# A change to a kernel

A Trainium2 kernel in Tile. Each change is traced through the code before it is run; then its result is given, and at the end why.

## The inputs

From the reference program:

~~~python
D_MODEL = 1024
BATCH = 1
SEQ = 256
DEPTH = 2
CTX_LEN = 256
GRID_W = 64
CONV_DIM = 512
CONV_K = 31
NA_HEADS = 8
HEAD_DIM = 64
NA_DIM = NA_HEADS * HEAD_DIM
NA_KH_MAX = 8
NA_KW = 16
ROPE_THETA = 10000.0
FFN_DIM = 2816
FFN_CONV_K = 3
N_BRANCH = 2
EPS = 1e-6
GLU_END = 2 * CONV_DIM
QKV_END = GLU_END + 3 * NA_DIM
IN_DIM = QKV_END + N_BRANCH * D_MODEL
kernel_name = "hybrid_conformer_natten_dit_trunk"
_drawn_inputs = setup_inputs
def setup_inputs(seed: int = 0) -> dict:
    key = jax.random.key(seed)
    ks = jax.random.split(key, 24)
    n = jax.random.normal
    f32 = jnp.float32
    D = D_MODEL
    return {
        "x": n(ks[0], (BATCH, SEQ, D), f32),
        "c": n(ks[1], (BATCH, D), f32),
        "ctx": n(ks[2], (BATCH, CTX_LEN, D), f32),
        "c_ctx": n(ks[3], (D,), f32),
        "w_ada": n(ks[4], (DEPTH, D, 6 * D), f32) * (0.5 * D ** -0.5),
        "b_ada": n(ks[5], (DEPTH, 6 * D), f32) * 0.02,
        "norm1_g": 1.0 + 0.02 * n(ks[6], (DEPTH, D), f32),
        "w_in": n(ks[7], (DEPTH, D, IN_DIM), f32) * D ** -0.5,
        "conv_dw": n(ks[8], (DEPTH, CONV_K, CONV_DIM), f32) * CONV_K ** -0.5,
        "conv_dw_b": n(ks[9], (DEPTH, CONV_DIM), f32) * 0.02,
        "conv_ln_g": 1.0 + 0.02 * n(ks[10], (DEPTH, CONV_DIM), f32),
        "conv_ln_b": n(ks[11], (DEPTH, CONV_DIM), f32) * 0.02,
        "w_conv_out": n(ks[12], (DEPTH, CONV_DIM, D), f32) * CONV_DIM ** -0.5,
        "na_rpb": n(ks[13], (DEPTH, NA_HEADS, 2 * NA_KH_MAX - 1, 2 * NA_KW - 1), f32) * 0.1,
        "w_na_out": n(ks[14], (DEPTH, NA_DIM, D), f32) * NA_DIM ** -0.5,
        "w_out": n(ks[15], (DEPTH, D, D), f32) * D ** -0.5,
        "norm2_g": 1.0 + 0.02 * n(ks[16], (DEPTH, D), f32),
        "w_up": n(ks[17], (DEPTH, D, 2 * FFN_DIM), f32) * D ** -0.5,
        "ffn_dw": n(ks[18], (DEPTH, FFN_CONV_K, 2 * FFN_DIM), f32) * FFN_CONV_K ** -0.5,
        "ffn_dw_b": n(ks[19], (DEPTH, 2 * FFN_DIM), f32) * 0.02,
        "w_down": n(ks[20], (DEPTH, FFN_DIM, D), f32) * FFN_DIM ** -0.5,
        "final_norm_g": 1.0 + 0.02 * n(ks[21], (D,), f32),
    }
def setup_inputs(seed=0):
    import zlib
    import numpy as np
    out = dict(_drawn_inputs(seed))
    spreads = {}
    factors = {'norm1_g': 8.0,
     'conv_dw_b': 8.0,
     'conv_ln_g': 8.0,
     'conv_ln_b': 8.0,
     'na_rpb': 8.0,
     'norm2_g': 6.84,
     'ffn_dw_b': 7.105,
     'final_norm_g': 2.748}
    for name, (base, spread) in spreads.items():
        noise = np.random.default_rng([zlib.crc32(name.encode()), seed]).standard_normal(out[name].shape)
        drawn = base * np.exp(spread * noise) if base else spread * noise
        out[name] = jnp.asarray(drawn.astype(out[name].dtype))
    for name, factor in factors.items():
        out[name] = (out[name] * factor).astype(out[name].dtype)
    return out
~~~

## The kernel

This version passes the check below.

~~~python
from contextlib import ExitStack
import concourse.bass as bass
import concourse.tile as tile
from concourse import mybir
from concourse._compat import with_exitstack
from concourse.masks import make_identity
F32 = mybir.dt.float32
F32R = mybir.dt.float32r
AF = mybir.ActivationFunctionType
ALU = mybir.AluOpType
AX = mybir.AxisListType
P = 128
D = 1024
KD = D // P
DEPTH = 2
S = 256
GW = 64
HEADS = 8
HD = 64
CONV = 512
KC = CONV // P
TAPS = 31
PAD = TAPS // 2
FFN = 2816
KF = FFN // P
EPS = 1e-6
MASKED = -1.0e30
UW = 1024
LAT, CTX = slice(0, S), slice(S, 2 * S)
N1G, DW, DWB, LNG, LNB, N2G, FDW, FDB, BADA, NPAR = 0, 8, 132, 136, 140, 144, 152, 284, 328, 376
U_GLU0, U_V, U_IN, U_BR, U_WO, U_UP, U_DN = 0, 2, 6, 36, 44, 52, 96
NU = 118
T_GLU, T_Q, T_K, T_GATE = 0, 6, 10, 14
SWAP16 = [(i + 16) % 32 for i in range(32)]
@with_exitstack
def trunk(ctx: ExitStack, tc: tile.TileContext, xt, cvec, wall, wada, params, bias_t, rope_t, out):
    nc = tc.nc
    pe, act, dve, pool, sp = nc.tensor, nc.scalar, nc.vector, nc.gpsimd, nc.sync
    PS = bass.MemoryType.PSUM
    cp = ctx.enter_context(tc.tile_pool(name="const", bufs=1))
    xp = ctx.enter_context(tc.tile_pool(name="x", bufs=1))
    wp = ctx.enter_context(tc.tile_pool(name="w", bufs=1))
    hp = ctx.enter_context(tc.tile_pool(name="h", bufs=1))
    tp = ctx.enter_context(tc.tile_pool(name="tmp", bufs=1))
    psp = ctx.enter_context(tc.tile_pool(name="ps", bufs=1, space=PS))
    uid = [0]
    def nm(s):
        uid[0] += 1
        return f"{s}_{uid[0]}"
    BANKS = {"main": 4, "sc": 2, "pt": 1, "po": 1}
    def psum(tag="main"):
        return psp.tile([P, 512], F32, tag=tag, bufs=BANKS[tag], name=nm(tag))
    def tmp(w=512):
        return tp.tile([P, w], F32, tag="t", bufs=5, name=nm("t"))
    def small(shape, tag, bufs=2):
        return tp.tile(shape, F32, tag=tag, bufs=bufs, name=nm(tag))
    def sl(w, i):
        return w[:, i * P : (i + 1) * P]
    side = []
    def add_side(gen):
        side.append(gen)
    def slot():
        for g in list(side):
            try:
                next(g)
            except StopIteration:
                side.remove(g)
    def whole(g):
        while True:
            try:
                next(g)
            except StopIteration as e:
                return e.value
    def finish(g):
        for _ in g:
            pass
        if g in side:
            side.remove(g)
    cv = cp.tile([P, KD, 2], F32, name="cv")
    sp.dma_start(cv, cvec)
    par = cp.tile([P, DEPTH * NPAR + KD], F32, name="par")
    sp.dma_start(par, params)
    ident = cp.tile([P, P], F32, name="ident")
    make_identity(nc, ident)
    ones = cp.tile([P, P], F32, name="ones")
    dve.memset(ones, 1.0 / CONV)
    mhalf = cp.tile([P, 4], F32, name="mhalf")
    dve.memset(mhalf, -0.5)
    sil = cp.tile([P, KD, 32], F32, name="sil")
    dve.memset(sil, 0.0)
    act.activation(sil[:, :, 0:2], cv, AF.Silu)
    def pr(l, off, n):
        return par[:, l * NPAR + off : l * NPAR + off + n]
    def raw_unit(src):
        r = wp.tile([P, UW], F32, tag="raw", bufs=4, name=nm("raw"))
        sp.dma_start(r, src)
        return r
    lo_turn = [0, (0, 1)]
    def wunit(l, u):
        r = raw_unit(wall[l, u])
        hi = wp.tile([P, UW], F32R, tag="whi", bufs=4, name=nm("whi"))
        lo = wp.tile([P, UW], F32R, tag="wlo", bufs=4, name=nm("wlo"))
        act.copy(hi, r)
        lo_turn[0] += 1
        e = (dve, pool)[lo_turn[1][lo_turn[0] % len(lo_turn[1])]]
        e.tensor_tensor(lo, r, hi.bitcast(F32), ALU.subtract)
        return hi, lo
    def cols(w, i):
        return sl(w[0], i), sl(w[1], i)
    def mm3(ps, w, xh, xl, start, stop):
        pe.matmul(ps, w[0], xh, start=start, stop=False)
        pe.matmul(ps, w[0], xl, start=False, stop=False)
        pe.matmul(ps, w[1], xh, start=False, stop=stop)
    def group(ps, ws, xh, xl, c, half=True):
        n = len(ws)
        for k in range(n):
            mm3(ps[:, c], ws[k], xh[k][:, c], xl[k][:, c], k == 0, k == n - 1)
            if half and k == n // 2 - 1 and c.stop - c.start > S:
                slot()
        if half:
            slot()
        return ps
    def unit8(l, u):
        w = wunit(l, u)
        return [cols(w, i) for i in range(KD)]
    mods = [cp.tile([P, 6 * KD, 2], F32, name=f"mod{l}") for l in range(DEPTH)]
    def ada_products(l, j, bank):
        ps = psum(bank)
        for u in range(2):
            r = raw_unit(wada[l, 2 * j + u])
            for g in range(4):
                pe.matmul(
                    ps[32 * g : 32 * g + 32, :S], sil[:, 4 * u + g, :], r[:, g * S : (g + 1) * S],
                    start=u == 0, stop=u == 1,
                )
        ev = tp.tile([P, S], F32, tag="ev", bufs=2, name=nm("ev"))
        act.copy(ev, ps[:, :S])
        return ev
    def ada_sums(l, j, ev):
        n = slice(j, j + 9, 8) if l == 0 and j < 8 else slice(2 * j, 2 * j + 2)
        pt = psum("pt")
        for i in range(2):
            pe.transpose(sl(pt, i), sl(ev, i), ident)
        m = mods[l][:, n, :]
        dve.tensor_reduce(m, pt[:, :S].rearrange("p (i g s) -> p i s g", i=2, g=4)[:, :, 0:2, :], AX.X, ALU.add)
        b = par[:, l * NPAR + BADA : l * NPAR + BADA + 6 * KD][:, n].unsqueeze(2).to_broadcast([P, 2, 2])
        dve.tensor_tensor(m, m, b, ALU.add)
    def ada_all(chunks):
        late = None
        for l, j in chunks:
            ev = ada_products(l, j, "sc")
            if late:
                ada_sums(*late)
            late = (l, j, ev)
            yield
            yield
        yield
        ada_sums(*late)
    def ada_now(j):
        ev = ada_products(0, j, "po")
        yield
        ada_sums(0, j, ev)
        gain(0, 1, N1G, j)
    def mod2(l, part, k):
        return mods[l][:, part * KD + k, :]
    def mod(l, part, k, s):
        return mod2(l, part, k)[:, s : s + 1]
    gains = {}
    def gain(l, part, off, k):
        if (l, part) not in gains:
            gains[l, part] = cp.tile([P, KD, 2], F32, name=f"gain{l}_{part}")
        a = gains[l, part][:, k, :]
        g = pr(l, off + k, 1).to_broadcast([P, 2])
        dve.scalar_tensor_tensor(a, mod2(l, part, k), 1.0, g, ALU.add, ALU.mult)
    x = [xp.tile([P, 2 * S], F32, name=f"x{k}") for k in range(KD)]
    class SumSq:
        def __init__(self, T, e=pool):
            self.T, self.n, self.e = T, 0, e
            self.acc = tp.tile([P, 512], F32, tag="acc", bufs=2, name=nm("acc"))
        def add(self, src, last=False):
            T = self.T
            if self.n == 0:
                act.activation(self.acc[:, :T], src, AF.Square)
            else:
                q = tmp()
                act.activation(q[:, :T], src, AF.Square)
                e = dve if last else self.e
                e.tensor_tensor(self.acc[:, :T], self.acc[:, :T], q[:, :T], ALU.add)
            self.n += 1
    def rstd(acc, T, n, bank):
        nt = T // P
        pt = psum("pt")
        for t in range(nt):
            pe.transpose(sl(pt, t), sl(acc, t), ident)
        red = small([P, nt], "red")
        dve.tensor_reduce(red, pt[:, :T].rearrange("p (t k) -> p t k", t=nt), AX.X, ALU.add)
        dve.tensor_scalar(red, red, 1.0 / n, EPS, ALU.mult, ALU.add)
        rs = small([P, nt], "rs")
        pool.tensor_tensor(rs, red, mhalf[:, :nt], ALU.pow)
        yield
        rb = tmp()
        dve.tensor_copy(
            rb[:, :T].rearrange("p (t k) -> p t k", t=nt), rs.unsqueeze(2).to_broadcast([P, nt, P])
        )
        pb = psum(bank)
        for t in range(nt):
            pe.transpose(sl(pb, t), sl(rb, t), ident)
        return pb
    def h_tiles():
        return [[hp.tile([P, 512], F32R, tag=f"h{i}{k}", name=nm("h")) for k in range(KD)] for i in range(2)]
    def modulated(l, pb, scale, shift, k, h, streams):
        c = slice(streams[0] * S, (streams[-1] + 1) * S)
        T = c.stop - c.start
        hi, lo = h[0][k], h[1][k]
        y = tmp()
        dve.tensor_tensor(y[:, c], x[k][:, c], pb[:, :T], ALU.mult)
        f = tmp()
        for s in streams:
            cs = slice(s * S, (s + 1) * S)
            a, b = gains[l, scale][:, k, s : s + 1], mod(l, shift, k, s)
            act.activation(hi[:, cs], y[:, cs], AF.Identity, bias=b, scale=a)
            dve.tensor_scalar(f[:, cs], y[:, cs], a, b, ALU.mult, ALU.add)
        e = pool if k % 2 else dve
        e.tensor_tensor(lo[:, c], f[:, c], hi[:, c].bitcast(F32), ALU.subtract)
    def norm(l, acc, T, scale, shift, goff, h, streams):
        pb = yield from rstd(acc, T, D, "po")
        for k in range(KD):
            if streams[0] == 0:
                gain(l, scale, goff, k)
        for k in range(KD):
            modulated(l, pb, scale, shift, k, h, streams)
            if k % 2:
                yield
    class Attention:
        def __init__(self, l, eb, T, V, oh, ol):
            self.l, self.eb, self.T, self.V, self.oh, self.ol = l, eb, T, V, oh, ol
            self.todo, self.soft, self.pv = [], [], []
        def pair(self, j, qs, ks, bt):
            po = []
            lat, cx = [None, None], [None, None]
            for i in range(2):
                for qt in range(2):
                    self.todo.append((j, i, qt, qs, ks, bt, po, lat))
            if self.T > S:
                for i in range(2):
                    self.todo.append((j, i, None, qs, ks, bt, po, cx))
        def busy(self):
            return self.todo or self.soft or self.pv
        def run(self):
            while True:
                self.step()
                yield
        def step(self):
            for e in self.soft + self.pv:
                e[0] += 1
            if self.pv and self.pv[0][0] >= 1:
                self.pv.pop(0)[1]()
            if self.soft and self.soft[0][0] >= 2:
                self.turn(*self.soft.pop(0)[1:])
            if self.todo:
                it = self.todo.pop(0)
                (self.scores if it[2] is not None else self.ctx_scores)(it)
        def scores(self, it):
            j, i, qt, qs, ks, bt, po, pts = it
            c = slice(qt * P, (qt + 1) * P)
            ps = psum("sc")
            pe.matmul(ps, qs[:, i, c], ks[:, 0, i, :], start=True, stop=False)
            pe.matmul(ps, qs[:, i, c], ks[:, 1, i, :], start=False, stop=True)
            dve.tensor_tensor(ps[:, :S], ps[:, :S], bt[:, i, qt, :], ALU.add)
            mx = small([P, 1], "mx")
            dve.tensor_reduce(mx, ps, AX.X, ALU.max, negate=True)
            pp = self.eb.tile([P, 512], F32, tag="pp", bufs=2, name=nm("pp"))
            sm = small([P, 1], "sm")
            act.activation(pp, ps, AF.Exp, bias=mx, accum_out=sm)
            ri = small([P, 1], "ri")
            dve.reciprocal(ri, sm)
            dve.tensor_scalar_mul(pp, pp, ri)
            self.soft.append([0, it, pp])
        def ctx_scores(self, it):
            j, i, qt, qs, ks, bt, po, pts = it
            ps = psum("sc")
            for q in range(2):
                c = slice(S + q * P, S + (q + 1) * P)
                o = ps[:, q * S : (q + 1) * S]
                pe.matmul(o, qs[:, i, c], ks[:, 0, i, CTX], start=True, stop=False)
                pe.matmul(o, qs[:, i, c], ks[:, 1, i, CTX], start=False, stop=True)
            mx = small([P, 2], "mx2")
            dve.tensor_reduce(mx, ps.rearrange("p (q k) -> p q k", q=2), AX.X, ALU.max, negate=True)
            pp = self.eb.tile([P, 512], F32, tag="pp", bufs=2, name=nm("pp"))
            sm = small([P, 2], "sm2")
            for q in range(2):
                c = slice(q * S, (q + 1) * S)
                act.activation(pp[:, c], ps[:, c], AF.Exp, bias=mx[:, q : q + 1], accum_out=sm[:, q : q + 1])
            ri = small([P, 2], "ri2")
            dve.reciprocal(ri, sm)
            for q in range(2):
                c = slice(q * S, (q + 1) * S)
                dve.tensor_scalar_mul(pp[:, c], pp[:, c], ri[:, q : q + 1])
            self.soft.append([0, it, pp])
        def turn(self, it, pp):
            j, i, qt, qs, ks, bt, po, pts = it
            pt = psum("pt")
            if pts[i] is None:
                pts[i] = self.eb.tile([P, 4, S], F32, tag="pT", bufs=2, name=nm("pT"))
            if qt is not None:
                for kt in range(4):
                    pe.transpose(sl(pt, kt), sl(pp, kt), ident)
                act.copy(pts[i][:, :, qt * P : (qt + 1) * P], pt.rearrange("p (k q) -> p k q", k=4))
                if qt == 1 and i == 1:
                    self.pv.append([0, lambda: self.values(j, po, pts, LAT, range(4))])
            else:
                for q in range(2):
                    for kt in range(2):
                        pe.transpose(pt[:, kt * S + q * P : kt * S + (q + 1) * P], sl(pp, 2 * q + kt), ident)
                act.copy(pts[i][:, 0:2, :], pt.rearrange("p (k q) -> p k q", k=2))
                if i == 1:
                    self.pv.append([0, lambda: self.values(j, po, pts, CTX, range(2, 4))])
        def values(self, j, po, pts, c, kts):
            if not po:
                po.append(psum("po"))
            po = po[0]
            for kt in kts:
                for i in range(2):
                    h = 2 * j + i
                    pe.matmul(
                        po[i * HD : (i + 1) * HD, c], self.V[kt][:, h * HD : (h + 1) * HD],
                        pts[i][:, kt - kts[0], :], start=kt == kts[0], stop=kt == kts[-1],
                    )
            if c.stop == self.T:
                c = slice(0, self.T)
                act.copy(self.oh[j][:, c], po[:, c])
                dve.tensor_tensor(self.ol[j][:, c], po[:, c], self.oh[j][:, c].bitcast(F32), ALU.subtract)
    ss0 = SumSq(2 * S, dve)
    for k in range(KD):
        sp.dma_start(x[k], xt[k])
        ss0.add(x[k], k == KD - 1)
    h1 = h_tiles()
    ss = None
    for l in range(DEPTH):
        last = l == DEPTH - 1
        NS = 1 if last else 2
        T = NS * S
        ALL = slice(0, T)
        with ExitStack() as e1a:
            ea = e1a.enter_context(tc.tile_pool(name=f"ea{l}", bufs=1))
            cb = [ea.tile([P, NS, S], F32, name=f"cb{l}_{j}") for j in range(KC)]
            oh = [ea.tile([P, T], F32R, name=f"oh{l}_{j}") for j in range(4)]
            ol = [ea.tile([P, T], F32R, name=f"ol{l}_{j}") for j in range(4)]
            rope = ea.tile([P, 4, S], F32, name=f"rope{l}")
            us = [ea.tile([P, NS, S + 2 * PAD], F32, name=f"u{l}_{i}") for i in range(2)]
            for u in us:
                pool.memset(u, 0.0)
            gates = []
            def new_gate(pool_, n):
                g = pool_.tile([P, T], F32, name=f"g{l}_{n}")
                gates.append(g)
                return g
            taps = []
            def conv_tap(j, t):
                w = par[:, l * NPAR + DW + j * TAPS + t : l * NPAR + DW + j * TAPS + t + 1]
                src = us[j % 2][:, :, t : t + S]
                if t == 0:
                    dve.tensor_scalar(cb[j], src, w, pr(l, DWB + j, 1), ALU.mult, ALU.add)
                else:
                    dve.scalar_tensor_tensor(cb[j], src, w, cb[j], ALU.mult, ALU.add)
            def conv_run(n):
                while True:
                    for _ in range(n):
                        if taps:
                            conv_tap(*taps.pop(0))
                    yield
            def glu(j, pa, pg):
                while taps and taps[0][0] <= j - 2:
                    conv_tap(*taps.pop(0))
                sg = tmp()
                act.activation(sg[:, :T], pg[:, :T], AF.Sigmoid)
                dve.tensor_tensor(
                    us[j % 2][:, :, PAD : PAD + S],
                    pa[:, :T].rearrange("p (s t) -> p s t", s=NS),
                    sg[:, :T].rearrange("p (s t) -> p s t", s=NS), ALU.mult,
                )
                taps.extend((j, t) for t in range(TAPS))
            def in_group(t, c, tag="main"):
                return group(psum(tag), unit8(l, U_IN + t), *h1, c)
            def glu_groups(j):
                pa = in_group(T_GLU + 2 * (j - 1), ALL)
                pg = in_group(T_GLU + 2 * (j - 1) + 1, ALL)
                glu(j, pa, pg)
            def gate(pool_, n):
                ps = in_group(T_GATE + n, ALL)
                act.activation(new_gate(pool_, n), ps[:, :T], AF.Sigmoid)
            with ExitStack() as e1b:
                eb = e1b.enter_context(tc.tile_pool(name=f"eb{l}", bufs=1))
                V = [eb.tile([P, CONV], F32, name=f"V{l}_{t}") for t in range(4)]
                att = Attention(l, eb, T, V, oh, ol)
                def v_tile(pv, w, k, toks):
                    i = k % 2
                    for t in toks:
                        c = slice(t * P, (t + 1) * P)
                        b = slice(i * 512, (i + 1) * 512)
                        pe.matmul(pv[t], h1[0][k][:, c], w[0][:, b], start=k == 0, stop=False)
                        pe.matmul(pv[t], h1[1][k][:, c], w[0][:, b], start=False, stop=False)
                        pe.matmul(pv[t], h1[0][k][:, c], w[1][:, b], start=False, stop=k == KD - 1)
                if l == 0:
                    pg0 = [psum("sc") for _ in range(2)]
                    pv = [psum() for _ in range(4)]
                    nxt = ada_now(0)
                    next(nxt)
                    ps = whole(rstd(ss0.acc, 2 * S, D, "po"))
                    pb = tp.tile([P, 512], F32, tag="acc", bufs=2, name="rstd0")
                    act.copy(pb, ps)
                    finish(nxt)
                    wg = wv = None
                    for k in range(KD):
                        if k % 2 == 0:
                            wv = wunit(l, U_V + k // 2)
                        modulated(0, pb, 1, 0, k, h1, (0, 1))
                        if k + 1 < KD:
                            nxt = ada_now(k + 1)
                            next(nxt)
                        v_tile(pv, wv, k, range(4))
                        if k % 4 == 0:
                            wg = wunit(l, U_GLU0 + k // 4)
                        if k + 1 < KD:
                            finish(nxt)
                        for i in range(2):
                            mm3(pg0[i], cols(wg, 4 * i + k % 4), h1[0][k], h1[1][k], k == 0, k == KD - 1)
                    sp.dma_start(rope, rope_t)
                    glu(0, *pg0)
                else:
                    sp.dma_start(rope, rope_t)
                    pg0 = [psum("sc") for _ in range(2)]
                    for uu in range(2):
                        wg = wunit(l, U_GLU0 + uu)
                        for i in range(2):
                            for kk in range(4):
                                k = 4 * uu + kk
                                mm3(pg0[i][:, ALL], cols(wg, 4 * i + kk), h1[0][k][:, ALL], h1[1][k][:, ALL], k == 0, k == KD - 1)
                            slot()
                    glu(0, *pg0)
                    glu_groups(1)
                lo_turn[1] = (1,)
                conv = conv_run(3)
                add_side(conv)
                def qk(j):
                    bt = eb.tile([P, 2, 2, S], F32, tag="bias", bufs=2, name=nm("bias"))
                    sp.dma_start(bt, bias_t[l, j])
                    for what in range(2):
                        w = T if what == 0 else 2 * S
                        ps = in_group((T_Q, T_K)[what] + j, slice(0, w))
                        r1, r2 = tmp(), tmp()
                        dve.tensor_tensor(r1[:, LAT], ps[:, LAT], rope[:, 2 * what, :], ALU.mult)
                        dve.stream_shuffle(r2[:, LAT], ps[:, LAT], SWAP16)
                        dve.tensor_tensor(r2[:, LAT], r2[:, LAT], rope[:, 2 * what + 1, :], ALU.mult)
                        dve.tensor_tensor(r1[:, LAT], r1[:, LAT], r2[:, LAT], ALU.add)
                        f = eb.tile([P, 2, 512], F32R, tag="qk", name=nm("qk"))
                        act.copy(f[:, 0, LAT], r1[:, LAT])
                        dve.tensor_tensor(f[:, 1, LAT], r1[:, LAT], f[:, 0, LAT].bitcast(F32), ALU.subtract)
                        if w > S:
                            sc = HD ** -0.5 if what == 0 else 1.0
                            act.activation(f[:, 0, CTX], ps[:, CTX], AF.Identity, scale=sc)
                            dve.scalar_tensor_tensor(
                                f[:, 1, CTX], ps[:, CTX], sc, f[:, 0, CTX].bitcast(F32), ALU.mult, ALU.subtract
                            )
                        fb = f.bitcast(F32)
                        a, b = slice(0, HD), slice(HD, P)
                        while att.todo:
                            att.step()
                        if what == 0:
                            qs = eb.tile([P, 2, T], F32R, tag="qs", name=nm("qs"))
                            q = qs.bitcast(F32)
                            sp.dma_start(q[a, 0, :], fb[a, 0, :w])
                            sp.dma_start(q[b, 0, :], fb[a, 1, :w])
                            sp.dma_start(q[a, 1, :], fb[b, 1, :w])
                            sp.dma_start(q[b, 1, :], fb[b, 0, :w])
                        else:
                            ks = eb.tile([P, 2, 2, 2 * S], F32R, tag="ks", name=nm("ks"))
                            kk = ks.bitcast(F32)
                            for d in (a, b):
                                sp.dma_start(kk[d, :, 0, :], fb[a, :, :w])
                                sp.dma_start(kk[d, :, 1, :], fb[b, :, :w])
                    att.pair(j, qs, ks, bt)
                if l == 0:
                    for t in range(4):
                        act.copy(V[t], pv[t])
                    qk(0)
                    arun = att.run()
                    add_side(arun)
                    for j in range(1, 4):
                        glu_groups(j)
                        qk(j)
                else:
                    wvs = [wunit(l, U_V + uu) for uu in range(4)]
                    for half in range(2):
                        pv = {t: psum() for t in (2 * half, 2 * half + 1)}
                        for k in range(KD):
                            v_tile(pv, wvs[k // 2], k, pv)
                            if k % 2:
                                slot()
                        for t, p in pv.items():
                            act.copy(V[t], p)
                    qk(0)
                    arun = att.run()
                    add_side(arun)
                    for j in range(1, 4):
                        if j < 3:
                            glu_groups(j + 1)
                        qk(j)
                n = 0
                while att.busy() and n < 6:
                    gate(ea, n)
                    n += 1
                while att.busy():
                    slot()
                side.remove(arun)
            with ExitStack() as e1c:
                ec = e1c.enter_context(tc.tile_pool(name=f"ec{l}", bufs=1))
                if l == 0:
                    g1 = ada_all([(0, j) for j in range(8, 20)])
                    add_side(g1)
                sh_ = [ec.tile([P, T], F32R, name=f"sh{l}_{j}") for j in range(KC)]
                sl_ = [ec.tile([P, T], F32R, name=f"sl{l}_{j}") for j in range(KC)]
                def layer_norm():
                    flat = [c.rearrange("p s t -> p (s t)") for c in cb]
                    sm = tp.tile([P, 512], F32, tag="acc", bufs=2, name=nm("acc"))
                    while taps and taps[0][0] < KC - 1:
                        yield
                    pool.tensor_tensor(sm[:, :T], flat[0], flat[1], ALU.add)
                    pool.tensor_tensor(sm[:, :T], sm[:, :T], flat[2], ALU.add)
                    while taps:
                        yield
                    dve.tensor_tensor(sm[:, :T], sm[:, :T], flat[3], ALU.add)
                    yield
                    pm = psum("po")
                    pe.matmul(pm[:, :T], ones, sm[:, :T], start=True, stop=True)
                    s2 = SumSq(T)
                    for j in range(KC):
                        dve.tensor_tensor(flat[j], flat[j], pm[:, :T], ALU.subtract)
                        s2.add(flat[j], j == KC - 1)
                    yield
                    yield
                    pb = yield from rstd(s2.acc, T, CONV, "po")
                    for j in range(KC):
                        dve.tensor_tensor(flat[j], flat[j], pb[:, :T], ALU.mult)
                        act.activation(flat[j], flat[j], AF.Silu, bias=pr(l, LNB + j, 1), scale=pr(l, LNG + j, 1))
                        act.copy(sh_[j], flat[j])
                        dve.tensor_tensor(sl_[j], flat[j], sh_[j].bitcast(F32), ALU.subtract)
                        yield
                ln = layer_norm()
                add_side(ln)
                for n in range(n, 2 * KD):
                    lo_turn[1] = (1,) if taps else (0,)
                    gate(ec, n)
                while taps:
                    slot()
                side.remove(conv)
                z = h_tiles()
                ahead = []
                def attention_part(n):
                    w = unit8(l, U_BR + n)
                    ahead.append((w, group(psum(), w[KC:], oh, ol, ALL)))
                for n in range(2):
                    attention_part(n)
                finish(ln)
                for n in range(KD):
                    if n + 2 < KD:
                        attention_part(n + 2)
                    w, pa = ahead[n]
                    pc = group(psum("po"), w[:KC], sh_, sl_, ALL)
                    ta, tb = tmp(), tmp()
                    dve.tensor_tensor(ta[:, :T], pa[:, :T], gates[KD + n], ALU.mult)
                    dve.tensor_tensor(tb[:, :T], pc[:, :T], gates[n], ALU.mult)
                    dve.tensor_tensor(ta[:, :T], ta[:, :T], tb[:, :T], ALU.add)
                    act.copy(z[0][n][:, :T], ta[:, :T])
                    dve.tensor_tensor(z[1][n][:, :T], ta[:, :T], z[0][n][:, :T].bitcast(F32), ALU.subtract)
                if l == 0:
                    finish(g1)
                lo_turn[1] = (0, 1)
                def residual(ss_, ps, part, n, s, off):
                    c = slice(s * S, (s + 1) * S)
                    dve.scalar_tensor_tensor(x[n][:, c], ps[:, off : off + S], mod(l, part, n, s), x[n][:, c], ALU.mult, ALU.add)
                    ss_.add(x[n][:, c], n == KD - 1)
                h2 = z
                sss = []
                for s in range(NS):
                    ss_ = SumSq(S)
                    sss.append(ss_)
                    for n in range(KD):
                        ps = group(psum(), unit8(l, U_WO + n), *z, slice(s * S, (s + 1) * S))
                        residual(ss_, ps, 2, n, s, s * S)
                    if s == 0 and not last:
                        nl = norm(l, ss_.acc, S, 4, 3, N2G, h2, (0,))
                        add_side(nl)
        with ExitStack() as e2:
            ef = e2.enter_context(tc.tile_pool(name=f"ef{l}", bufs=1))
            if not last:
                finish(nl)
                nl = norm(l, sss[1].acc, S, 4, 3, N2G, h2, (1,))
                add_side(nl)
            else:
                nl = norm(l, sss[0].acc, S, 4, 3, N2G, h2, (0,))
                finish(nl)
            def ffn_conv(ps, t):
                c = tmp()[:, :T].rearrange("p (s t) -> p s t", s=NS)
                pv_ = ps[:, :T].rearrange("p (s t) -> p s t", s=NS)
                w = [pr(l, FDW + 3 * t + i, 1) for i in range(3)]
                act.activation(c, pv_, AF.Identity, bias=pr(l, FDB + t, 1), scale=w[1])
                dve.scalar_tensor_tensor(
                    c[:, :, 1:], pv_[:, :, : S - 1], w[0], c[:, :, 1:], ALU.mult, ALU.add
                )
                dve.scalar_tensor_tensor(
                    c[:, :, : S - 1], pv_[:, :, 1:], w[2], c[:, :, : S - 1], ALU.mult, ALU.add
                )
                return c
            fh, fl = [], []
            def ffn_out(i, pa, pg):
                cg = ffn_conv(pg, KF + i)
                act.activation(cg, cg, AF.Silu)
                ca = ffn_conv(pa, i)
                cg_, ca_ = (c.rearrange("p s t -> p (s t)") for c in (cg, ca))
                dve.tensor_tensor(ca_, ca_, cg_, ALU.mult)
                a = ef.tile([P, T], F32R, name=f"fh{l}_{i}")
                b = ef.tile([P, T], F32R, name=f"fl{l}_{i}")
                act.copy(a, ca_)
                pool.tensor_tensor(b, ca_, a.bitcast(F32), ALU.subtract)
                fh.append(a)
                fl.append(b)
            ups = [U_UP + t for i in range(KF) for t in (i, KF + i)]
            first = [unit8(l, u) for u in ups[:4]]
            pss = [psum("sc"), psum("sc"), psum(), psum()]
            if last:
                for k in range(KD):
                    for w, ps in zip(first, pss):
                        mm3(ps[:, ALL], w[k], h2[0][k][:, ALL], h2[1][k][:, ALL], k == 0, k == KD - 1)
            else:
                for s in range(NS):
                    for w, ps in zip(first, pss):
                        group(ps, w, *h2, slice(s * S, (s + 1) * S))
                        slot()
                    finish(nl)
                add_side(ada_all([(0, j) for j in range(20, 24)] + [(1, j) for j in range(24)]))
            ffn_out(0, pss[0], pss[1])
            ffn_out(1, pss[2], pss[3])
            for i in range(2, KF):
                pa = group(psum(), unit8(l, ups[2 * i]), *h2, ALL)
                pg = group(psum(), unit8(l, ups[2 * i + 1]), *h2, ALL)
                ffn_out(i, pa, pg)
            for g in list(side):
                finish(g)
            if not last:
                h1 = h_tiles()
            for s in range(NS):
                ss = SumSq(S)
                wu = None
                c = slice(s * S, (s + 1) * S)
                for n in range(KD):
                    ps = psum()
                    for k in range(KF):
                        t = n * KF + k
                        if t % 8 == 0:
                            wu = wunit(l, U_DN + t // 8)
                        mm3(ps[:, :S], cols(wu, t % 8), fh[k][:, c], fl[k][:, c], k == 0, k == KF - 1)
                        if k % 8 == 7:
                            slot()
                    residual(ss, ps, 5, n, s, 0)
                if not last:
                    nl = norm(1, ss.acc, S, 1, 0, N1G, h1, (s,))
                    add_side(nl)
                    if s == 1:
                        pass
    pb = whole(rstd(ss.acc, S, D, "po"))
    for k in range(0, KD, 2):
        y = tmp()
        for i in range(2):
            g = par[:, DEPTH * NPAR + k + i : DEPTH * NPAR + k + i + 1]
            dve.scalar_tensor_tensor(y[:, i * S : (i + 1) * S], x[k + i][:, :S], g, pb[:, :S], ALU.mult, ALU.mult)
        sp.dma_start(out[k // 2], y)
def _tiles(w):
    import numpy as np
    k, n = w.shape
    return np.ascontiguousarray(w.reshape(k // P, P, n // P, P).transpose(2, 1, 0, 3)).reshape(n // P, P, k)
def _units(w_in, w_conv_out, w_na_out, w_out, w_up, w_down):
    import numpy as np
    t_in = _tiles(w_in)
    glu0 = [np.concatenate([t_in[0][:, h], t_in[4][:, h]], axis=1) for h in (slice(0, 512), slice(512, 1024))]
    v = w_in[:, 2048:2560].reshape(4, 2, P, 512).transpose(0, 2, 1, 3).reshape(4, P, UW)
    glu = [t_in[i] for j in range(1, 4) for i in (j, 4 + j)]
    branch = np.concatenate([_tiles(w_conv_out), _tiles(w_na_out)], axis=2)
    down = _tiles(w_down).reshape(8, P, KF, P).transpose(0, 2, 1, 3).reshape(22, 8, P, P)
    down = down.transpose(0, 2, 1, 3).reshape(22, P, UW)
    return np.stack([*glu0, *v, *glu, *t_in[8:16], *t_in[20:36], *branch, *_tiles(w_out), *_tiles(w_up), *down])
def _ada_units(w):
    import numpy as np
    u = w.reshape(DEPTH, 2, 4, P, 24, S).transpose(0, 4, 1, 3, 2, 5).reshape(DEPTH, 48, P, UW).copy()
    u[0, :16] = w[0][:, : 2 * D].reshape(2, 4, P, 2, 8, P).transpose(4, 0, 2, 1, 3, 5).reshape(16, P, UW)
    return u
def _rope_tables():
    import numpy as np
    half = HD // 2
    inv = (np.float32(10000.0) ** (-np.arange(0, half, 2, dtype=np.float32) / np.float32(half))).astype(np.float32)
    t = np.arange(S)
    pos = np.stack([(t // GW), (t % GW)]).astype(np.float32)
    d = np.arange(P) % HD
    ang = pos[d // half] * inv[d % 16][:, None]
    cos, sin = np.cos(ang.astype(np.float64)), np.sin(ang.astype(np.float64))
    sin = np.where((d % half < 16)[:, None], -sin, sin)
    sc = HD ** -0.5
    return np.stack([cos * sc, sin * sc, cos, sin], axis=1).astype(np.float32)
def _bias_layout(rpb):
    import numpy as np
    c = np.arange(GW)
    start = np.clip(c - 8, 0, GW - 16)
    kc = np.arange(GW)
    inside = (kc[None] >= start[:, None]) & (kc[None] < start[:, None] + 16)
    at = np.where(inside, kc[None] - c[:, None] + 15, 0)
    t = rpb[:, :, 4:11][:, :, :, at]
    t = np.where(inside, t, np.float32(MASKED))
    t = t.transpose(0, 3, 1, 2, 4).reshape(DEPTH, GW, HEADS, 7 * GW)
    rows = [t[:, :, :, (3 - r) * GW : (7 - r) * GW] for r in range(4)]
    b = np.stack(rows, axis=1).reshape(DEPTH, 2, P, 4, 2, S)
    return np.ascontiguousarray(b.transpose(0, 3, 2, 4, 1, 5))
def kernel(**inputs):
    import numpy as np
    import concourse.bacc as bacc
    from concourse.bass_utils import run_bass_kernel_spmd
    a = {k: np.asarray(v) for k, v in inputs.items()}
    f32 = np.float32
    def chan(v):
        return v.reshape(-1, P).T
    xs = np.concatenate([a["x"][0], a["ctx"][0]], axis=0)
    par = []
    for l in range(DEPTH):
        par += [
            chan(a["norm1_g"][l]),
            a["conv_dw"][l].reshape(TAPS, KC, P).transpose(2, 1, 0).reshape(P, -1),
            chan(a["conv_dw_b"][l]), chan(a["conv_ln_g"][l]), chan(a["conv_ln_b"][l]), chan(a["norm2_g"][l]),
            a["ffn_dw"][l].reshape(3, 2 * KF, P).transpose(2, 1, 0).reshape(P, -1),
            chan(a["ffn_dw_b"][l]), chan(a["b_ada"][l]),
        ]
    par.append(chan(a["final_norm_g"]))
    arrays = {
        "xt": np.ascontiguousarray(xs.T.reshape(KD, P, 2 * S)),
        "cvec": np.ascontiguousarray(np.stack([a["c"][0].reshape(KD, P).T, a["c_ctx"].reshape(KD, P).T], axis=2)),
        "wall": np.stack([
            _units(*(a[n][l] for n in ("w_in", "w_conv_out", "w_na_out", "w_out", "w_up", "w_down")))
            for l in range(DEPTH)
        ]),
        "wada": _ada_units(a["w_ada"]),
        "params": np.ascontiguousarray(np.concatenate(par, axis=1)),
        "bias_t": _bias_layout(a["na_rpb"]),
        "rope_t": _rope_tables(),
    }
    nc = bacc.Bacc("TRN2", target_bir_lowering=False, num_devices=1)
    args = [
        nc.dram_tensor(f"in_{n}", v.shape, mybir.dt.from_np(v.dtype), kind="ExternalInput").ap()
        for n, v in arrays.items()
    ]
    out = nc.dram_tensor("out_0", (KD // 2, P, 2 * S), F32, kind="ExternalOutput").ap()
    with tile.TileContext(nc) as tc:
        trunk(tc, *args, out)
    r = run_bass_kernel_spmd(nc, [{f"in_{n}": v for n, v in arrays.items()}], core_ids=[0])
    got = r.results[0]["out_0"]
    return np.ascontiguousarray(got.reshape(KD // 2, P, 2, S).transpose(0, 2, 1, 3).reshape(D, S).T).reshape(1, S, D).astype(f32, copy=False)
~~~

## The check

Each version is built for the chip and then run in the instruction-level simulator with its race detector on. The run must end, and the outputs must be finite and agree with the reference within bounds. A version can fail by a data race, a semaphore race, a deadlock, NaN or inf, wrong values, a read of memory that it has not written, or a refusal by the build. The simulator fills memory that was never written with NaN and refuses most reads of bytes that still belong to an earlier tile. Tile gives a tile its slot at its first write; tiles of one tag take their slots in the order in which the code first writes them, while other ready work may be reordered; a deadlock over slots is found when the kernel is built.

## Change 1, to the kernel above

~~~diff
--- before.py
+++ after.py
@@ -96,10 +96,10 @@
         sp.dma_start(r, src)
         return r
     lo_turn = [0, (0, 1)]
-    def wunit(l, u):
+    def wunit(l, u, at=None):
         r = raw_unit(wall[l, u])
-        hi = wp.tile([P, UW], F32R, tag="whi", bufs=4, name=nm("whi"))
-        lo = wp.tile([P, UW], F32R, tag="wlo", bufs=4, name=nm("wlo"))
+        hi = (at or wp).tile([P, UW], F32R, tag="whi", bufs=4, name=nm("whi"))
+        lo = (at or wp).tile([P, UW], F32R, tag="wlo", bufs=4, name=nm("wlo"))
         act.copy(hi, r)
         lo_turn[0] += 1
         e = (dve, pool)[lo_turn[1][lo_turn[0] % len(lo_turn[1])]]
@@ -120,8 +120,8 @@
         if half:
             slot()
         return ps
-    def unit8(l, u):
-        w = wunit(l, u)
+    def unit8(l, u, at=None):
+        w = wunit(l, u, at)
         return [cols(w, i) for i in range(KD)]
     mods = [cp.tile([P, 6 * KD, 2], F32, name=f"mod{l}") for l in range(DEPTH)]
     def ada_products(l, j, bank):
@@ -156,6 +156,30 @@
             yield
         yield
         ada_sums(*late)
+    def ada_vector(l, chunks, streams):
+        for j in chunks:
+            accs = [tp.tile([P, 512], F32, tag="acc", bufs=2, name=nm("acc")) for s in streams]
+            for u in range(4):
+                r = raw_unit(wada[l, 4 * j + u])
+                for i in range(2):
+                    k = 2 * u + i
+                    w = r[:, i * 512 : (i + 1) * 512]
+                    for s, acc in zip(streams, accs):
+                        c = sil[:, k, s : s + 1]
+                        if k == 0:
+                            dve.tensor_scalar_mul(acc, w, c)
+                        else:
+                            dve.scalar_tensor_tensor(acc, w, c, acc, ALU.mult, ALU.add)
+                yield
+            yield
+            yield
+            for s, acc in zip(streams, accs):
+                pt = psum("pt")
+                for i in range(4):
+                    pe.transpose(sl(pt, i), sl(acc, i), ident)
+                m = mods[l][:, 4 * j : 4 * j + 4, s]
+                dve.tensor_reduce(m, pt.rearrange("p (i k) -> p i k", i=4), AX.X, ALU.add)
+                dve.tensor_tensor(m, m, pr(l, BADA + 4 * j, 4), ALU.add)
     def ada_now(j):
         ev = ada_products(0, j, "po")
         yield
@@ -166,41 +190,48 @@
     def mod(l, part, k, s):
         return mod2(l, part, k)[:, s : s + 1]
     gains = {}
-    def gain(l, part, off, k):
+    def gain(l, part, off, k, ns=2):
         if (l, part) not in gains:
             gains[l, part] = cp.tile([P, KD, 2], F32, name=f"gain{l}_{part}")
-        a = gains[l, part][:, k, :]
-        g = pr(l, off + k, 1).to_broadcast([P, 2])
-        dve.scalar_tensor_tensor(a, mod2(l, part, k), 1.0, g, ALU.add, ALU.mult)
+        a = gains[l, part][:, k, :ns]
+        g = pr(l, off + k, 1).to_broadcast([P, ns])
+        dve.scalar_tensor_tensor(a, mod2(l, part, k)[:, :ns], 1.0, g, ALU.add, ALU.mult)
     x = [xp.tile([P, 2 * S], F32, name=f"x{k}") for k in range(KD)]
     class SumSq:
         def __init__(self, T, e=pool):
             self.T, self.n, self.e = T, 0, e
             self.acc = tp.tile([P, 512], F32, tag="acc", bufs=2, name=nm("acc"))
+            self.parts = [self.acc]
         def add(self, src, last=False):
             T = self.T
             if self.n == 0:
                 act.activation(self.acc[:, :T], src, AF.Square)
+            elif last and T == S:
+                q = self.acc[:, S:]
+                dve.tensor_tensor(q, src, src, ALU.mult)
+                self.parts.append(q)
             else:
                 q = tmp()
                 act.activation(q[:, :T], src, AF.Square)
                 e = dve if last else self.e
                 e.tensor_tensor(self.acc[:, :T], self.acc[:, :T], q[:, :T], ALU.add)
             self.n += 1
-    def rstd(acc, T, n, bank):
-        nt = T // P
+    def rstd(ss, n, bank):
+        nt, np_ = ss.T // P, len(ss.parts)
         pt = psum("pt")
-        for t in range(nt):
-            pe.transpose(sl(pt, t), sl(acc, t), ident)
+        for i, p in enumerate(ss.parts):
+            for t in range(nt):
+                pe.transpose(sl(pt, t * np_ + i), sl(p, t), ident)
         red = small([P, nt], "red")
-        dve.tensor_reduce(red, pt[:, :T].rearrange("p (t k) -> p t k", t=nt), AX.X, ALU.add)
+        dve.tensor_reduce(red, pt[:, : ss.T * np_].rearrange("p (t k) -> p t k", t=nt), AX.X, ALU.add)
         dve.tensor_scalar(red, red, 1.0 / n, EPS, ALU.mult, ALU.add)
         rs = small([P, nt], "rs")
         pool.tensor_tensor(rs, red, mhalf[:, :nt], ALU.pow)
         yield
+        yield
         rb = tmp()
         dve.tensor_copy(
-            rb[:, :T].rearrange("p (t k) -> p t k", t=nt), rs.unsqueeze(2).to_broadcast([P, nt, P])
+            rb[:, : ss.T].rearrange("p (t k) -> p t k", t=nt), rs.unsqueeze(2).to_broadcast([P, nt, P])
         )
         pb = psum(bank)
         for t in range(nt):
@@ -218,19 +249,21 @@
         for s in streams:
             cs = slice(s * S, (s + 1) * S)
             a, b = gains[l, scale][:, k, s : s + 1], mod(l, shift, k, s)
-            act.activation(hi[:, cs], y[:, cs], AF.Identity, bias=b, scale=a)
-            dve.tensor_scalar(f[:, cs], y[:, cs], a, b, ALU.mult, ALU.add)
+            i1 = act.activation(hi[:, cs], y[:, cs], AF.Identity, bias=b, scale=a)
+            i2 = dve.tensor_scalar(f[:, cs], y[:, cs], a, b, ALU.mult, ALU.add)
         e = pool if k % 2 else dve
         e.tensor_tensor(lo[:, c], f[:, c], hi[:, c].bitcast(F32), ALU.subtract)
-    def norm(l, acc, T, scale, shift, goff, h, streams):
-        pb = yield from rstd(acc, T, D, "po")
+        return i1, i2
+    def norm(l, acc, scale, shift, goff, h, streams):
+        pb = yield from rstd(acc, D, "po")
         for k in range(KD):
             if streams[0] == 0:
-                gain(l, scale, goff, k)
+                gain(l, scale, goff, k, 1 if l == DEPTH - 1 and scale == 4 else 2)
         for k in range(KD):
-            modulated(l, pb, scale, shift, k, h, streams)
+            done = modulated(l, pb, scale, shift, k, h, streams)
             if k % 2:
                 yield
+        return done
     class Attention:
         def __init__(self, l, eb, T, V, oh, ol):
             self.l, self.eb, self.T, self.V, self.oh, self.ol = l, eb, T, V, oh, ol
@@ -406,7 +439,7 @@
                     pv = [psum() for _ in range(4)]
                     nxt = ada_now(0)
                     next(nxt)
-                    ps = whole(rstd(ss0.acc, 2 * S, D, "po"))
+                    ps = whole(rstd(ss0, D, "po"))
                     pb = tp.tile([P, 512], F32, tag="acc", bufs=2, name="rstd0")
                     act.copy(pb, ps)
                     finish(nxt)
@@ -539,7 +572,7 @@
                         s2.add(flat[j], j == KC - 1)
                     yield
                     yield
-                    pb = yield from rstd(s2.acc, T, CONV, "po")
+                    pb = yield from rstd(s2, CONV, "po")
                     for j in range(KC):
                         dve.tensor_tensor(flat[j], flat[j], pb[:, :T], ALU.mult)
                         act.activation(flat[j], flat[j], AF.Silu, bias=pr(l, LNB + j, 1), scale=pr(l, LNG + j, 1))
@@ -583,23 +616,23 @@
                 h2 = z
                 sss = []
                 for s in range(NS):
-                    ss_ = SumSq(S)
+                    ss_ = SumSq(S, dve if last else pool)
                     sss.append(ss_)
                     for n in range(KD):
                         ps = group(psum(), unit8(l, U_WO + n), *z, slice(s * S, (s + 1) * S))
                         residual(ss_, ps, 2, n, s, s * S)
                     if s == 0 and not last:
-                        nl = norm(l, ss_.acc, S, 4, 3, N2G, h2, (0,))
+                        nl = norm(l, ss_, 4, 3, N2G, h2, (0,))
                         add_side(nl)
         with ExitStack() as e2:
             ef = e2.enter_context(tc.tile_pool(name=f"ef{l}", bufs=1))
             if not last:
                 finish(nl)
-                nl = norm(l, sss[1].acc, S, 4, 3, N2G, h2, (1,))
+                nl = norm(l, sss[1], 4, 3, N2G, h2, (1,))
                 add_side(nl)
             else:
-                nl = norm(l, sss[0].acc, S, 4, 3, N2G, h2, (0,))
-                finish(nl)
+                nl = norm(l, sss[0], 4, 3, N2G, h2, (0,))
+                done = whole(nl)
             def ffn_conv(ps, t):
                 c = tmp()[:, :T].rearrange("p (s t) -> p s t", s=NS)
                 pv_ = ps[:, :T].rearrange("p (s t) -> p s t", s=NS)
@@ -622,11 +655,13 @@
                 a = ef.tile([P, T], F32R, name=f"fh{l}_{i}")
                 b = ef.tile([P, T], F32R, name=f"fl{l}_{i}")
                 act.copy(a, ca_)
-                pool.tensor_tensor(b, ca_, a.bitcast(F32), ALU.subtract)
+                (dve if i >= KF - 2 else pool).tensor_tensor(b, ca_, a.bitcast(F32), ALU.subtract)
                 fh.append(a)
                 fl.append(b)
             ups = [U_UP + t for i in range(KF) for t in (i, KF + i)]
-            first = [unit8(l, u) for u in ups[:4]]
+            lo_turn[1] = (1,) if last else (0, 1)
+            first = [unit8(l, u, ef if last else None) for u in ups[:4]]
+            lo_turn[1] = (0, 1)
             pss = [psum("sc"), psum("sc"), psum(), psum()]
             if last:
                 for k in range(KD):
@@ -638,19 +673,26 @@
                         group(ps, w, *h2, slice(s * S, (s + 1) * S))
                         slot()
                     finish(nl)
-                add_side(ada_all([(0, j) for j in range(20, 24)] + [(1, j) for j in range(24)]))
+                def ada_rest():
+                    yield from ada_all([(0, j) for j in range(20, 24)] + [(1, j) for j in range(8)])
+                    yield from ada_vector(1, range(4, 12), (0,))
+                add_side(ada_rest())
             ffn_out(0, pss[0], pss[1])
             ffn_out(1, pss[2], pss[3])
             for i in range(2, KF):
-                pa = group(psum(), unit8(l, ups[2 * i]), *h2, ALL)
-                pg = group(psum(), unit8(l, ups[2 * i + 1]), *h2, ALL)
+                with ExitStack() as after:
+                    if last and i < 4:
+                        for d in done:
+                            after.enter_context(tc.issue_after(d.ins))
+                    w = [unit8(l, ups[2 * i + t]) for t in range(2)]
+                pa, pg = (group(psum(), w_, *h2, ALL) for w_ in w)
                 ffn_out(i, pa, pg)
             for g in list(side):
                 finish(g)
             if not last:
                 h1 = h_tiles()
             for s in range(NS):
-                ss = SumSq(S)
+                ss = SumSq(S, dve if last else pool)
                 wu = None
                 c = slice(s * S, (s + 1) * S)
                 for n in range(KD):
@@ -664,11 +706,11 @@
                             slot()
                     residual(ss, ps, 5, n, s, 0)
                 if not last:
-                    nl = norm(1, ss.acc, S, 1, 0, N1G, h1, (s,))
+                    nl = norm(1, ss, 1, 0, N1G, h1, (s,))
                     add_side(nl)
                     if s == 1:
                         pass
-    pb = whole(rstd(ss.acc, S, D, "po"))
+    pb = whole(rstd(ss, D, "po"))
     for k in range(0, KD, 2):
         y = tmp()
         for i in range(2):
@@ -693,6 +735,7 @@
     import numpy as np
     u = w.reshape(DEPTH, 2, 4, P, 24, S).transpose(0, 4, 1, 3, 2, 5).reshape(DEPTH, 48, P, UW).copy()
     u[0, :16] = w[0][:, : 2 * D].reshape(2, 4, P, 2, 8, P).transpose(4, 0, 2, 1, 3, 5).reshape(16, P, UW)
+    u[1, 16:] = w[1][:, 2 * D :].reshape(4, 2, P, 8, 512).transpose(3, 0, 2, 1, 4).reshape(32, P, UW)
     return u
 def _rope_tables():
     import numpy as np
~~~

### Trace

1. Hunks in order.
- `wunit`/`unit8` get `at`, which picks the pool for tags `whi` and `wlo`.
- `ada_vector` is new. It uses tags `acc`, `raw` and `pt`, and writes `mods[l][:, 4j:4j+4, s]`.
- `gain` gets `ns`.
- `SumSq` gets `parts`; for `T == S` the last square goes to `acc[:, S:]`.
- `rstd` takes the object and yields twice.
- `modulated` and `norm` return two instructions.
- The `SumSq` engine and the last two `fl` subtracts move to `dve` in some cases.
- In layer 1 the four `first` units live in `ef`, with lows on `pool`.
- `ada_rest` replaces the list of 28 chunks.
- The up loop builds two units first, under `tc.issue_after` in some trips.
- `_ada_units` re-lays rows 16 to 47 of layer 1.

2. Host layout against `ada_vector`. `w[1][:, 2*D:]` is 1024 by 4096. `reshape(4, 2, P, 8, 512)` reads a row as 256u+128i+p and a column as 512j'+c. The transpose gives (j', u, p, i, c), so the row index is 4j'+u with free index 512i+c. Placed at 16, it is `wada[1, 4*j + u]` with j = j'+4. First trip: j=4, u=0, i=0 reads k=0 and columns 2048 to 2559, which are chunks 16 to 19. Last trip: j=11, u=3, i=1 gives k=7, row 47, chunks 44 to 47. The size is 32·128·1024 on both sides. The layout agrees.

3. Products and sums. `sil[:, k, s:s+1]` is a [P,1] fp32 scalar for K tile k, which matches `cvec`. k=0 initialises `acc` with `tensor_scalar_mul`; the other seven accumulate in place at the same addresses. Four fp32 transposes fill 512 columns of one `pt` bank, 128 each. The reduce over the innermost axis gives [P,4], since after the transpose the partition is the output channel. The output slice is [P,4] and the bias `pr(l, BADA + 4*j, 4)` ends at 48 at most. Shapes and values are right.

4. Are all modulation values written? `ada_all` does layer 0 j=20..23 (chunks 40..47, part 5) and layer 1 j=0..7 (chunks 0..15, parts 0 and 1, both streams). Rows 0..15 of layer 1 keep their old layout. Parts 2 to 5 of layer 1 get stream 0 only. Readers: `residual` in layer 1 runs with `NS = 1`, so s=0. Shift part 3 is read at stream 0. `gain` for part 4 reads both columns by default, but the call passes 1 when `l == DEPTH - 1 and scale == 4`, and `mod2(...)[:, :ns]` cuts the read. Part 1 with ns=2 is backed by `ada_all`. No unwritten column is reached.

5. Does `ada_rest` end before its readers? `for g in list(side): finish(g)` drains it before the down projection and before `norm(1, ...)`. That closes it whatever the slot count is.

6. Slots of `acc` (2). In the layer 0 FFN, `sss[0]` and `sss[1]` are read by their norms, and the second is finished before `add_side(ada_rest())`. Each vector chunk makes one tile, read by its own transposes before the next chunk's. The down-projection sums come after the drain. No third live tile exists.

7. `SumSq.parts`. For T=256, `acc[:, 256:]` is 256 wide and disjoint from `acc[:, :256]`. It is written by the `last` call, which happens at n=7 and at j=3. `rstd` has np_=2, nt=2: transposes land at blocks 0, 2 (part 0) and 1, 3 (part 1). The reduce over `(t k)` with k=256 adds both parts of each t. For T=512, np_=1 and blocks are 0..3 as before. All 512 columns are written before the reduce. `src, src` are one SBUF operand, so the quadrants match.

8. Does the extra yield in `rstd` delay a norm past its reader? A norm now needs 6 resumptions for all eight k.
- Layer 1 entry, stream 1: slots are 4 in the GLU0 loop and 2 in `glu_groups(1)`, since width 256 gives one per group. Four more follow in V half 0, making 10 before half 1 reads the context columns.
- Stream 0: the down projection of s=1 gives 16.
- The FFN's stream-1 norm is closed by `finish(nl)` before s=1 groups; the WO one by the `finish(nl)` at the head of `e2`.
- `layer_norm` is closed by `finish(ln)`.

Every reader follows its writer in the trace.

9. Bank `po` (1) in those windows: the stream-1 norm holds it from resumption 3 to 6, and attention starts only after V and `qk(0)`. `layer_norm` uses `pm` before its `pb`, and `pc` comes after `finish(ln)`. `pt` is reduced or copied out before any yield in each user. `rs` lives one yield longer with two slots and no overlapping second norm. No circular wait arises.

10. Space in `ef`. Layer 1: 44 tiles of 1 KiB plus 8 weight tiles of 4 KiB is 76 KiB. Layer 0's `ef` holds 44 of 2 KiB, 88 KiB, and already builds over the same base pools. Layer 1 is under that peak. The `ef` tiles overlay `ea` bytes whose accesses all come earlier in the trace, so the waits run backwards only.

11. `issue_after`. `done` is (ScalarE activation, VectorE tensor_scalar) of k=7, obtained through `whole(nl)`, which returns the generator's value. In layer 0 `last and i < 4` skips the name. The block adds edges from later copies and subtracts to earlier instructions on the same engine. Could an earlier one need a later one? Its inputs are `y`, `gains` and `mods`, its outputs `h` and `f` slots, all from earlier code, so no cycle forms. The edge carries no data; data dependences are still tracked. Whether the builder's return value has `.ins` is not shown.

12. Two units built before two groups: `whi`/`wlo` have 4 slots, so the previous pair plus this pair fit. `raw` tiles are freed by each unit's copy and subtract. With `(1,)` the index is modulo 1, giving `pool`; its operands are SBUF. The `dve` subtract for i of 20 and 21 is also SBUF to SBUF.

13. Weighing. No fault was found on any path. The riskiest new access is the read of `mods[1]` parts 2 to 5, written for stream 0 only; the `1 if l == DEPTH - 1 and scale == 4 else 2` argument closes it. The remaining doubt is the `issue_after` handle. The forecast is a pass.

Verdict before the run: it passes the check (chance of passing: 89 in 100).

### Result

The version passed the check.

## Why change 1 passed

A near version read memory that it had not written, or went out of bounds:

~~~text
RuntimeError: Attempt to read data for sbuf tensor mod1_90 (id: 13) accessed memory that's partially uninitialized
~~~

From that version to this one:

~~~diff
--- before.py
+++ after.py
@@ -172,4 +172,6 @@
                             dve.scalar_tensor_tensor(acc, w, c, acc, ALU.mult, ALU.add)
                 yield
+            yield
+            yield
             for s, acc in zip(streams, accs):
                 pt = psum("pt")
@@ -189,10 +191,10 @@
         return mod2(l, part, k)[:, s : s + 1]
     gains = {}
-    def gain(l, part, off, k):
+    def gain(l, part, off, k, ns=2):
         if (l, part) not in gains:
             gains[l, part] = cp.tile([P, KD, 2], F32, name=f"gain{l}_{part}")
-        a = gains[l, part][:, k, :]
-        g = pr(l, off + k, 1).to_broadcast([P, 2])
-        dve.scalar_tensor_tensor(a, mod2(l, part, k), 1.0, g, ALU.add, ALU.mult)
+        a = gains[l, part][:, k, :ns]
+        g = pr(l, off + k, 1).to_broadcast([P, ns])
+        dve.scalar_tensor_tensor(a, mod2(l, part, k)[:, :ns], 1.0, g, ALU.add, ALU.mult)
     x = [xp.tile([P, 2 * S], F32, name=f"x{k}") for k in range(KD)]
     class SumSq:
@@ -257,5 +259,5 @@
         for k in range(KD):
             if streams[0] == 0:
-                gain(l, scale, goff, k)
+                gain(l, scale, goff, k, 1 if l == DEPTH - 1 and scale == 4 else 2)
         for k in range(KD):
             done = modulated(l, pb, scale, shift, k, h, streams)
~~~

`ada_vector(1, range(4, 12), (0,))` writes `mods[l][:, 4 * j : 4 * j + 4, s]` for s = 0 only. Chunks 16 to 47 of `mods[1]`, which are parts 2 to 5, therefore never get column 1. The easiest break is `gain` for part 4 in layer 1. Its source was the two-column `mod2(l, part, k)`. It now reads `mod2(l, part, k)[:, :ns]`, and `norm` passes `1 if l == DEPTH - 1 and scale == 4 else 2`.

The other readers of parts 2, 3 and 5 in layer 1 go through `mod(l, part, k, s)`, one column, with s = 0: `residual` by `NS = 1`, the shift by the streams `(0,)` passed to `norm`. Part 1 keeps two columns, because `ada_all` fills chunks 0 to 15 for both streams.

The near version's `gain` took both columns. Its message, `mod1_90` "partially uninitialized", names the layer 1 tile and fits that half-written source. The rule comes from the message and the stated check: here, every byte that `gain` reads must have been written. The two added yields in `ada_vector` write no bytes of `mods`, so they do not explain that message.

On a chip the near version's extra column would likely be harmless: column 1 of that gain has no reader in layer 1 (not run).

The trace in hindsight. Step 4 decided it: chunks 16 to 47 have stream 0 only, and the `ns` argument narrows the one two-column reader. The recounts hold: rows 16 to 47 in step 2; 6 resumptions against 10 and 16 in step 8; 76 KiB against 88 KiB in step 10. Step 11 left open whether the builder's return value has `.ins`. The pass settles that, and shows that neither the build nor the run found a cycle from the added edges.

To carry over. When a change stops computing one column of a shared tile, list every reader of that tile and check the width of each, including those that compute a value nobody uses later. The simulator refuses most such reads themselves.
